# A change to a kernel

A Trainium2 kernel in raw Bass. Each change is traced through the code before it is run; then its result is given, and at the end why.

## The inputs

From the reference program:

~~~python
D_MODEL = 1024
BATCH = 1
SEQ = 512
DEPTH = 1
PLE_DIM = 256
MLA_HEADS = 4
QK_NOPE_DIM = 128
QK_ROPE_DIM = 64
QK_HEAD_DIM = QK_NOPE_DIM + QK_ROPE_DIM
V_HEAD_DIM = 128
Q_LORA_RANK = 256
KV_LORA_RANK = 128
ROPE_THETA = 10000.0
MLA_WIDTH = MLA_HEADS * V_HEAD_DIM
Q_BLOCK = 128
MLSTM_HEADS = 4
MLSTM_HEAD_DIM = 128
MLSTM_WIDTH = MLSTM_HEADS * MLSTM_HEAD_DIM
CONV_WIDTH = 4
CHUNK = 64
D_MIX = MLA_WIDTH + MLSTM_WIDTH
IN_SIZES = (Q_LORA_RANK, KV_LORA_RANK, QK_ROPE_DIM, MLSTM_WIDTH, MLSTM_WIDTH, MLSTM_WIDTH, MLSTM_WIDTH, MLSTM_HEADS, MLSTM_HEADS)
D_IN = sum(IN_SIZES)
D_FF = ((8 * D_MODEL + 3 * 256 - 1) // (3 * 256)) * 256
EPS = 1e-6
DIFF_HEADS = 4
DIFF_HEAD_DIM = 64
DIFF_WIDTH = DIFF_HEADS * 2 * DIFF_HEAD_DIM
FOX_HEADS = 8
FOX_HEAD_DIM = 64
FOX_WIDTH = FOX_HEADS * FOX_HEAD_DIM
MIX_WIDTH = DIFF_WIDTH + FOX_WIDTH
IN_COLS = 3 * DIFF_WIDTH + 3 * FOX_WIDTH + FOX_HEADS
D_FF_2 = 4 * D_MODEL
N_BUCKETS = 32
MAX_DISTANCE = 128
NEG = -1e30
def setup_inputs(seed=0):
    out = dict(first_inputs(seed))
    for name, value in second_inputs(seed + 1).items():
        if name != "x":
            out[name + "_2"] = value
    return out
def setup_inputs(seed=0):
    import zlib
    import numpy as np
    out = dict(_drawn_inputs(seed))
    spreads = {}
    factors = {'q_norm': 4.841,
     'kv_norm': 2.756,
     'conv_b': 14.835,
     'gate_bias_i': 200.0,
     'b_f_2': 48.032,
     'lam_q1_2': 200.0,
     'lam_k1_2': 4.229,
     'lam_q2_2': 120.336,
     'lam_k2_2': 21.592,
     'subln_g_2': 2.743,
     'mlstm_norm': 5.226}
    for name, (base, spread) in spreads.items():
        noise = np.random.default_rng([zlib.crc32(name.encode()), seed]).standard_normal(out[name].shape)
        drawn = base * np.exp(spread * noise) if base else spread * noise
        out[name] = __import__('jax').numpy.asarray(drawn.astype(out[name].dtype))
    for name, factor in factors.items():
        out[name] = (out[name] * factor).astype(out[name].dtype)
    return out
~~~

## The kernel

This version passes the check below. Parts that the changes do not touch are left out, as marked.

~~~python
import math
from contextlib import ExitStack
import numpy as np
import concourse.bass as bass
from concourse import mybir
F32 = mybir.dt.float32
F32R = mybir.dt.float32r
I32 = mybir.dt.int32
ALU = mybir.AluOpType
ACT = mybir.ActivationFunctionType
AXIS_X = mybir.AxisListType.X
P = 128
S = 512
ST = S // P
D = 1024
KD = D // P
# ... lines 17 to 19 left out
ML_H, ML_D, ML_W, TAPS = 4, 128, 512, 4
# ... lines 21 to 42 left out
SLAB = 8
PHASES = [("mv", 4), ("gates1", 1), ("mq", 4), ("mk", 4), ("mo0", 1), ("mo1", 1), ("mo2", 1), ("mo3", 1),
          ("cq0", 1), ("cq1", 1), ("ckv", 1), ("kpe", 1), ("uqpe", 1), ("ukv", 1),
          ("uq", 1), ("out1", KD), ("glu", 2 * KF1), ("down1", 3 * KD), ("proj", 2), ("ple", KD),
          ("dv", 4), ("dq0", 1), ("dk0", 1), ("dq1", 1), ("dk1", 1), ("dq2", 1), ("dk2", 1), ("dq3", 1), ("dk3", 1),
          ("fq0", 1), ("fk0", 1), ("fq1", 1), ("fk1", 1), ("gates2", 1), ("fv", 4),
          ("fq2", 1), ("fk2", 1), ("fq3", 1), ("fk3", 1), ("out2", KD),
          ("up_0", HALF2), ("down_0", 2 * KD), ("up_1", HALF2), ("down_1", 2 * KD)]
GROUP = 4
SLAB0, NSLABS = {}, 0
for _name, _n in PHASES:
    SLAB0[_name] = NSLABS
# ... lines 55 to 72 left out
    _add += _a
ADDS = {name: a for name, _, a in NORMS}
SPLITS = ([f"mv{t}" for t in range(ST)] + [f"mq{h}" for h in range(4)] + [f"mk{h}" for h in range(4)] + ["r"]
          + ["cq0", "cq1", "ckv", "kpe0", "kpe1", "qpe0", "qpe1"] + [f"v{t}" for t in range(ST)]
          + [f"kn{h}" for h in range(4)] + [f"qn{h}" for h in range(4)] + ["p0", "p1"]
          + [f"dv{t}" for t in range(ST)] + ["dq0", "dk0"] + [f"bias{h}" for h in range(4)]
          + ["dq1", "dk1", "dq2", "dk2", "dq3", "dk3", "fq0", "fk0", "fq1", "fk1"]
          + ["ncum"] + [f"fv{t}" for t in range(ST)] + ["fq2", "fk2", "fq3", "fk3"])
SPLIT_NO = {name: n for n, name in enumerate(SPLITS)}
ATTN = ["ml", "mla", "df", "fx"]
HEADS = {"ml": ML_H, "mla": MLA_H, "df": DF_H, "fx": FX_H}
PER_UNIT = {"ml": (2, 1), "mla": (1, 1), "df": (2, 2), "fx": (1, 1)}
# ... lines 85 to 91 stand in the diff
_s = _e = _u = _h = 0
for _name in ATTN:
    SCORE0[_name], EXP0[_name], UNIT0[_name], HEAD0[_name] = _s, _e, _u, _h
    _s += HEADS[_name] * ST * PER_UNIT[_name][0]
    _e += HEADS[_name] * ST * PER_UNIT[_name][1]
    _u += HEADS[_name] * ST
    _h += HEADS[_name]
NEXP = _e
LAG_EXP, LAG_NORM, LAG_T, LAG_LO, LAG_PV = 1, 2, 3, 4, 5
LAG_HEAD = LAG_PV + ST
LAG_TAIL = {"ml": LAG_PV + 1, "mla": LAG_PV + 1, "df": LAG_HEAD + 2, "fx": LAG_PV + 1}
PAIR_START, PAIR_COLS = (0, 3 * P), 11 * P
MIX_HI, MIX_LO, SET = 0, 8, 16
# ... lines 105 to 107 left out
PROB, MO, TMP, SSUM, SQ, RSTD, NTILES = 0, 4, 8, 10, 11, 13, 14
RANK_SQ = (PROB + 3, SQ + 1, MO + 2)
# ... lines 110 to 112 left out
SCORE_BANKS = {"ml": (0, 1, 2, 6), "mla": (0, 1, 2), "df": (0, 1, 2, 6), "fx": (0, 1, 2)}
CTX_BANKS = {"ml": (5,), "mla": (5, 6), "df": (5,), "fx": (5, 6)}
def at(n, it, per):
    return it * per + n
# ... lines 117 to 119 left out
def first_turn(it):
    return isinstance(it, int) and it == 0
def plan_psum(sem):
    uses, freed = {}, {}
    def use(key, bank, full, free, turns=1, step=0):
        uses[key] = (bank, freed.get(bank), full)
        freed[bank] = (free[0], free[1] + (turns - 1) * step)
    def slab(name, n=0):
        return (sem.slab_used, SLAB0[name] + n + 1)
    def split(name):
        return (sem.operand_lo, SPLIT_NO[name] + 1)
    def stat(name, used, value, bank_of=STAT_BANK):
        n = NORM_NO[name]
        use(("stat", name), bank_of, (sem.stat_ready, n + 1), (sem.root_done, n + 1))
        use(("spread", name), bank_of, (sem.spread_ready, n + 1), (used, value))
    def fill(key):
        if key[:2] == "qn":
            filled = slab("uq") if key == "qn3" else (sem.operand_filled, int(key[2]))
            use(key, STAT_BANK, filled, split(key))
        elif key[:2] == "mo":
            use(key, STAT_BANK, slab(key), (sem.gate_in, int(key[2]) + 1))
        else:
            use(key, STAT_BANK, slab(key), (sem.projected, PROJECTED.index(key) + 1))
    def attention(a, tail=None):
# ... lines 144 to 150 left out
        for u in range(HEADS[a] * ST):
            for j in range(per):
# ... lines 153 to 157 left out
                use(("score", a, u, j), SCORE_BANKS[a][(per * u + j) % len(SCORE_BANKS[a])], (sem.score_ready, n + 1), free)
            n = UNIT0[a] + u
            use(("pT", a, u), PT_BANKS[n % 2], (sem.pT_ready, n + 1), (sem.pT_lo, n + 1))
            if u % ST == ST - 1:
                n = HEAD0[a] + u // ST
                free = {"ml": (sem.sq_done, SQ0.get(f"ml{u // ST}", 0) + 1), "df": (sem.ctx_scaled, u // ST + 1)}
                use(("ctx", a, u // ST), CTX_BANKS[a][u // ST % len(CTX_BANKS[a])], (sem.ctx_ready, (UNIT0[a] + u + 1) // 2), free.get(a, (sem.mix_lo, n + 1)))
    use("lambda", 0, (sem.lambda_ready, 1), (sem.lambda_exp, 1))
    for t in range(ST):
        use(f"mv{t}", t, slab("mv", 3), split(f"mv{t}"))
    stat("attn_pre", sem.rstd_copied, 1)
    use("gates1", 4, slab("gates1"), (sem.gate_rows, 2))
    for n, name in enumerate([f"mq{h}" for h in range(4)] + [f"mk{h}" for h in range(4)]):
        use(name, (5, 6, 0, 1, 2, 3, 5, 6)[n], slab(name[:2], int(name[2])), (sem.conv_in, n + 1))
    for h in range(2):
        use(f"mo{h}", h, slab(f"mo{h}"), (sem.gate_in, h + 1))
    use("gate_cols", 4, (sem.gate_cols_ready, 1), (sem.gate_cols_done, 1))
    use("bias", STAT_BANK, (sem.bias_ready, 1), (sem.bias_row, 1))
    attention("ml", 1)
    for n, name in enumerate(("cq0", "cq1", "ckv")):
        use(name, n, slab(name), (sem.rank_copied, n + 1))
    use("kpe", 3, slab("kpe"), (sem.rope_read, 1))
# ... lines 180 to 182 left out
    for n in range(4):
        use(f"qpe{n}", (0, 1, 2, 6)[n], slab("uqpe"), (sem.rope_read, 2 + n // 2))
    for t in range(ST):
        use(f"v{t}", (4, 7, 0, 1)[t], (sem.values_ready, t + 1), split(f"v{t}"))
    for h in range(4):
        use(f"kn{h}", (2, 6, 4, 7)[h], slab("ukv") if h == 3 else (sem.keys_ready, h + 1), split(f"kn{h}"))
    use("qn0", 0, (sem.first_head, 1), split("qn0"))
    attention("mla")
    for i in range(2):
        use(("out1", i), i, (sem.slab_used, SLAB0["out1"] + i + 1), (sem.out_copied, i + 1), 4, 2)
    stat("attn_post", sem.y_scaled, KD)
    stat("ffn_pre", sem.rstd_copied, 2)
    def glu_free(i):
        return (sem.gate_scaled if i % 2 == 0 else sem.up_scaled, i // 2 + 1)
    for i in range(GROUP):
        use(("first", "glu", i), i, (sem.slab_used, SLAB0["glu"] + GROUP), glu_free(i))
    for i in range(4):
        use(("glu", i), (4, 5, 6, 0)[i], (sem.slab_used, SLAB0["glu"] + i + 1), glu_free(i), KF1 // 2, 2)
    for i in range(2):
        use(("down1", i), i, (sem.slab_used, SLAB0["down1"] + 3 * i + 3), (sem.out_copied, KD + i + 1), 4, 2)
# ... lines 203 to 212 stand in the diff
    for n, name in enumerate(("dq0", "dk0", "dq1")):
        use(name, (5, 6, 4)[n], slab(name), (sem.projected, n + 1))
    attention("df", ML_H + 1)
    use("gates2", 0, slab("gates2"), (sem.forget_row, 1))
    for t in range(ST):
        use(f"fv{t}", t + 3, slab("fv", 3), split(f"fv{t}"))
    attention("fx")
    for i in range(2):
        use(("out2", i), i, (sem.slab_used, SLAB0["out2"] + i + 1), (sem.out_copied, 2 * KD + i + 1), 4, 2)
    stat("post_2", sem.y_scaled, 3 * KD)
    stat("mlp_pre_2", sem.rstd_copied, 4)
    for half in range(2):
        if half == 0:
            for i in range(GROUP):
                use(("first", "up", i), (0, 1, 4, 5)[i], (sem.slab_used, SLAB0["up_0"] + GROUP), (sem.relu_done, i + 1))
                if i < 2:
                    use(("second", "up", i), 2 + i, (sem.slab_used, SLAB0["up_0"] + GROUP + i + 1), (sem.relu_done, GROUP + i + 1))
        for i in range(2):
            use(("up", half, i), (6, 0)[i], (sem.slab_used, SLAB0[f"up_{half}"] + i + 1),
                (sem.relu_done, half * HALF2 + i + 1), HALF2 // 2, 2)
        for i in range(2):
            use(("down", half, i), 2 + i, (sem.slab_used, SLAB0[f"down_{half}"] + 2 * i + 2),
                (sem.half_copied if half == 0 else sem.half_added, i + 1), 4, 2)
    stat("mlp_post_2", sem.y_scaled, 4 * KD)
    return uses
class Semaphores:
    def __init__(self, new):
        self.slab_hi = new("slab_hi")
        self.slab_lo = new("slab_lo")
        self.slab_used = new("slab_used")
# ... lines 243 to 257 left out
        self.h_done = new("h_done")
# ... lines 259 to 303 left out
        self.proj_done = new("proj_done")
        self.ple_sigmoid = new("ple_sigmoid")
# ... lines 306 to 328 left out
def build(nc, xT, pT_in, pos_in, cols_in, square_in, onehot_in, relb_in, stream, out):
    scratch = nc.dram_tensor("bias_rows", [DF_H, S], F32, kind="Internal").ap()
    with ExitStack() as ctx:
        def sb(name, shape, dt):
            return ctx.enter_context(nc.sbuf_tensor(name, shape, dt))
# ... lines 334 to 353 left out
        bank = [ctx.enter_context(nc.psum_tensor(f"bank{n}", [P, S], F32)) for n in range(8)]
        ident = square[:, 0]
        ident_r, mask_r, flip_r = (square_r[:, n] for n in range(3))
        def t(n):
            return tiles[:, n]
# ... lines 359 to 362 left out
        sem = Semaphores(lambda name: ctx.enter_context(nc.semaphore(name)))
        uses = plan_psum(sem)
        slab_loaded = [ctx.enter_context(nc.semaphore(f"slab_loaded{n}")) for n in range(2)]
        x_loaded = [ctx.enter_context(nc.semaphore(f"x_loaded{k}")) for k in range(KD)]
        def full(eng, key, it=0, step=0):
            b, _, (filled, value) = uses[key]
            eng.wait_ge(filled, at(value, it, step))
            return bank[b]
# ... lines 371 to 405 left out
        def _(sp):
            def load(n, slot):
                sp.dma_start(raw[:, slot], stream[n]).then_inc(slab_loaded[slot], 16)
# ... lines 409 to 412 left out
            with sp.Fori(1, NSLABS // 2) as it:
                for n in range(2):
                    sp.wait_ge(sem.slab_lo, it * 2 + (n - 1))
                    load(it * 2 + n, n)
            for n in range(NSLABS // 2 * 2, NSLABS):
                sp.wait_ge(sem.slab_lo, n - 1)
                load(n, n % 2)
            for k in range(KD):
                sp.wait_ge(sem.h_done, 4 * KD + k + 1)
# ... lines 422 to 424 left out
        def _(pool):
# ... lines 426 to 443 left out
            for k in range(2):
                pool.dma_start(t(TMP + k), pT_in[k * P:(k + 1) * P, :]).then_inc(sem.p_loaded, 16)
# ... lines 446 to 452 left out
        def _(pe):
            def claim(key):
                b, before, _ = uses[key]
                if before:
                    pe.wait_ge(*before)
                return bank[b]
            def three(o, ws, xs, first, last):
                pe.matmul(o, ws[0], xs[0], start=first, stop=False)
                pe.matmul(o, ws[0], xs[1], start=False, stop=False)
                return pe.matmul(o, ws[1], xs[0], start=False, stop=last)
            def slab(n, slot, blk, width=P):
                return [w[:, slot, blk * P:blk * P + width] for w in (w_hi, w_lo)]
            def arrived(name, n=0, it=0, step=0):
                s = SLAB0[name] + n
                pe.wait_ge(sem.slab_lo, at(s + 1, it, step))
                return s % 2
            def u(k):
                return u_hi[:, k], u_lo[:, k]
# ... lines 471 to 474 left out
            def features(key, slot, blk, xs):
                o = claim(key)
                for k, x in enumerate(xs):
                    last = three(o[:, :], slab(0, slot, blk + k), x, k == 0, k == len(xs) - 1)
                return last
            def tokens(key, name, fresh=None, norm=None):
                for n in range(KD // 2):
                    slot = arrived(name, n)
                    for k in (2 * n, 2 * n + 1):
                        if fresh is not None:
                            u_ready(fresh, k)
                        for i in range(ST):
# ... lines 487 to 489 left out
                            last = three(o[:, :], x, w, k == 0, k == KD - 1)
                            if norm and k == KD - 1 and i == 0:
                                stat(norm)
                    last.then_inc(sem.slab_used, 1)
            def group(keys, name, r, norm=None):
                for n in range(KD // 2):
                    slot = arrived(name, n)
                    for k in (2 * n, 2 * n + 1):
                        u_ready(r, k)
                        for i, key in enumerate(keys):
                            o = claim(key) if k == 0 else bank[uses[key][0]]
                            last = three(o[:, :], slab(0, slot, (k % 2) * GROUP + i), u(k), k == 0, k == KD - 1)
                            if norm and k == KD - 1 and i == 0:
                                stat(norm)
                    last.then_inc(sem.slab_used, 1)
            def stat(name):
                o = claim(("stat", name))
                if name == "cq":
                    pe.wait_ge(sem.sq_done, SQ0[name] + 2)
                    for i in range(ST):
                        for k in range(2):
                            last = pe.matmul(o[:, i:i + 1], t(RANK_SQ[k])[:, i * P:(i + 1) * P], col("one"), start=k == 0, stop=k == 1)
                    last.then_inc(sem.stat_ready, 1)
# ... lines 513 to 518 left out
                for i in range(ST):
                    last = pe.matmul(o[:, i:i + 1], squares[:, i * P:(i + 1) * P], col("one"), start=True, stop=True)
                last.then_inc(sem.stat_ready, 1)
            def spread(name):
# ... lines 523 to 525 left out
                for i in range(ST):
                    last = pe.matmul(o[:, i * P:(i + 1) * P], rstds[:, n, i:i + 1].to_broadcast([P, P]), ident, start=True, stop=True)
                last.then_inc(sem.spread_ready, 1)
            def projection(key):
                features(key, arrived(key), 0, [u(k) for k in range(KD)]).then_inc(sem.slab_used, 1)
            def attention(a, score, values, tail, fill=projection):
                units = HEADS[a] * ST
                for step in range(units + LAG_TAIL[a]):
                    v = step - LAG_PV
                    if 0 <= v < units and v % 2:
# ... lines 536 to 558 left out
                        last = pe.matmul(both, first_w[1], first_x[0], start=False, stop=True)
                        last.then_inc(sem.ctx_ready, 1)
# ... lines 561 to 563 left out
                    if 0 <= v < units:
# ... lines 565 to 568 left out
                        for j in range(i + 1):
                            last = pe.transpose(o[:, j * P:(j + 1) * P], tiles[:, src, j * P:(j + 1) * P], ident)
                        last.then_inc(sem.pT_ready, 1)
# ... lines 572 to 583 left out
            features("gates1", arrived("gates1"), 0, [u(k) for k in range(KD)]).then_inc(sem.slab_used, 1)
            spread("attn_pre")
            for name in ("mq", "mk"):
                for h in range(ML_H):
                    features(f"{name}{h}", arrived(name, h), 0, [u(k) for k in range(KD)]).then_inc(sem.slab_used, 1)
            for h in range(2):
                features(f"mo{h}", arrived(f"mo{h}"), 0, [u(k) for k in range(KD)]).then_inc(sem.slab_used, 1)
            o = claim("gate_cols")
            pe.wait_ge(sem.gate_scanned, 1)
            for n in range(2):
                for i in range(ST):
                    c = (n * ST + i) * ML_H
                    last = pe.transpose(o[:, c:c + ML_H], tiles[0:ML_H, TMP + n, i * P:(i + 1) * P], square[0:ML_H, 0, 0:ML_H])
            last.then_inc(sem.gate_cols_ready, 1)
            pe.wait_ge(sem.onehot_loaded, 32)
            pe.matmul(claim("bias")[0:DF_H, :], rel_bias, onehot, start=True, stop=True).then_inc(sem.bias_ready, 1)
# ... lines 600 to 619 left out
            slot = arrived("uqpe")
            pe.wait_ge(sem.operand_lo, SPLIT_NO["cq1"] + 1)
            for n in range(4):
                last = features(f"qpe{n}", slot, 2 * n, [u(0), u(1)])
            last.then_inc(sem.slab_used, 1)
            slot = arrived("ukv")
            pe.wait_ge(sem.operand_lo, SPLIT_NO["ckv"] + 1)
            for i in range(ST):
                x = [part[:, 2, i * P:(i + 1) * P] for part in (u_hi, u_lo)]
                three(claim(f"v{i}")[:, :], x, slab(0, slot, 4, S), True, True).then_inc(sem.values_ready, 1)
            for h in range(MLA_H):
                features(f"kn{h}", slot, h, [u(2)]).then_inc(sem.slab_used if h == MLA_H - 1 else sem.keys_ready, 1)
            spread("ml3")
            uq = arrived("uq")
            features("qn0", uq, 0, [u(0), u(1)]).then_inc(sem.first_head, 1)
            def mla_fill(key):
                h = int(key[2])
                features(key, uq, 2 * h, [u(0), u(1)]).then_inc(sem.slab_used if h == MLA_H - 1 else sem.operand_filled, 1)
# ... lines 638 to 648 left out
            def output_projection(name, norm, heads):
                pe.wait_ge(sem.mix_lo, heads)
                def turn(it):
                    for i in range(2):
                        slot = arrived(name, i, it, 2)
                        key = (name, i)
                        o = claim(key) if first_turn(it) else bank[uses[key][0]]
                        if not first_turn(it):
                            pe.wait_ge(sem.out_copied, at((0 if name == "out1" else 2 * KD) + i + 1 - 2, it, 2))
                        for k in range(KD):
                            last = three(o[:, :], slab(0, slot, k), pair(MIX_HI + k, MIX_LO + k), k == 0, k == KD - 1)
                        last.then_inc(sem.slab_used, 1)
# ... lines 661 to 663 left out
                stat(norm)
                spread(norm)
            output_projection("out1", "attn_post", 8)
            group([("first", "glu", i) for i in range(GROUP)], "glu", 1, "ffn_pre")
            def glu(it):
                for i in range(4):
                    slot = arrived("glu", i, it, 4)
                    o = claim(("glu", i)) if isinstance(it, int) else bank[uses[("glu", i)][0]]
                    if not isinstance(it, int):
                        pe.wait_ge(sem.gate_scaled if i % 2 == 0 else sem.up_scaled, at(i // 2 + 1 - 2, it, 2))
                    for k in range(KD):
                        last = three(o[:, :], slab(0, slot, k), u(k), k == 0, k == KD - 1)
                        if isinstance(it, int) and i == 0 and k == 0:
                            spread("ffn_pre")
                    last.then_inc(sem.slab_used, 1)
# ... lines 679 to 681 left out
            def down1(it):
                for i in range(2):
                    o = None
                    for n in range(3):
                        slot = arrived("down1", 3 * i + n, it, 6)
                        if n == 0:
                            key = ("down1", i)
                            o = claim(key) if first_turn(it) else bank[uses[key][0]]
                            if not first_turn(it):
                                pe.wait_ge(sem.out_copied, at(KD + i + 1 - 2, it, 2))
                        for k in range(SLAB * n, min(SLAB * n + SLAB, KF1)):
                            if first_turn(it) and i == 0:
                                pe.wait_ge(sem.hidden_lo, k + 1)
                            last = three(o[:, :], slab(0, slot, k % SLAB), pair(k, KF1 + k), k == 0, k == KF1 - 1)
                        last.then_inc(sem.slab_used, 1)
            down1(0)
            with pe.Fori(1, KD // 2) as it:
                down1(it)
            stat("ffn_post")
            pe.wait_ge(sem.operand_lo, SPLIT_NO["p1"] + 1)
            for n in range(2):
                slot = arrived("proj", n)
                for m in range(4):
                    last = features(f"proj{4 * n + m}", slot, 2 * m, [u(6), u(7)])
# ... lines 706 to 724 stand in the diff
                projection(key)
            def df_score(n, h, i):
                w = (i + 1) * P
                if n == 0:
                    pe.wait_ge(sem.operand_lo, SPLIT_NO["bias3"] + 1)
                if i == 0:
                    pe.wait_ge(sem.operand_lo, SPLIT_NO[f"dk{h}"] + 1)
                near = min(w, BIAS_W)
                for j in range(2):
                    rows = slice(j * DF_D, (j + 1) * DF_D)
                    o = claim(("score", "df", n, j))
                    three(o[:, 0:w], pair(QH + h, QL + h, rows, slice(i * P, w)), pair(KH + h, KL + h, rows, slice(0, w)), True, False)
# ... lines 737 to 742 left out
            features("gates2", arrived("gates2"), 0, [u(k) for k in range(KD)]).then_inc(sem.slab_used, 1)
            tokens("fv", "fv")
            def fx_score(n, h, i):
                w = (i + 1) * P
                o = claim(("score", "fx", n, 0))
# ... lines 748 to 752 left out
                three(o[:, 0:w], pair(QH + h // 2, QL + h // 2, rows, slice(i * P, w)),
# ... lines 754 to 758 left out
            attention("fx", fx_score, lambda h, j: pair(VH + j, VL + j, cols_=slice(h // 2 * P, (h // 2 + 1) * P)), False)
            output_projection("out2", "post_2", 20)
            group([("first", "up", i) for i in range(GROUP)], "up_0", 4, "mlp_pre_2")
            for half in range(2):
                first_loop = 0 if half else GROUP // 2
                def up(it, half=half, first_loop=first_loop):
                    for i in range(2):
                        slot = arrived(f"up_{half}", i, it, 2)
                        key = ("second", "up", i) if half == 0 and isinstance(it, int) and it == first_loop else ("up", half, i)
                        o = claim(key) if isinstance(it, int) else bank[uses[key][0]]
                        if not isinstance(it, int):
                            pe.wait_ge(sem.relu_done, at(half * HALF2 + i + 1 - 2, it, 2))
                        for k in range(KD):
                            last = three(o[:, :], slab(0, slot, k), u(k), k == 0, k == KD - 1)
                            if half == 0 and isinstance(it, int) and it == first_loop and i == 0 and k == 0:
                                spread("mlp_pre_2")
                        last.then_inc(sem.slab_used, 1)
# ... lines 776 to 780 left out
                def down(it, half=half):
                    for i in range(2):
                        o = None
                        for n in range(2):
                            slot = arrived(f"down_{half}", 2 * i + n, it, 4)
                            if n == 0:
                                key = ("down", half, i)
                                free = sem.half_copied if half == 0 else sem.half_added
                                o = claim(key) if first_turn(it) else bank[uses[key][0]]
                                if not first_turn(it):
                                    pe.wait_ge(free, at(i + 1 - 2, it, 2))
                            for k in range(SLAB * n, SLAB * n + SLAB):
                                if first_turn(it) and i == 0:
                                    pe.wait_ge(sem.hidden_lo, KF1 + half * HALF2 + k + 1)
                                last = three(o[:, :], slab(0, slot, k % SLAB), pair(k, HALF2 + k), k == 0, k == HALF2 - 1)
                            last.then_inc(sem.slab_used, 1)
# ... lines 797 to 802 left out
        def _(act):
            def slab_hi(s, it=0, step=0):
                s += 1
                if isinstance(it, int) and at(s, it, step) >= NSLABS:
                    return
                act.wait_ge(slab_loaded[s % 2], at((s // 2 + 1) * 16, it, step // 2 * 16))
                if s >= 2:
                    act.wait_ge(sem.slab_used, at(s - 1, it, step))
                nc.scalar.activation(w_hi[:, s % 2], raw[:, s % 2], ACT.Copy).then_inc(sem.slab_hi, 1)
            def operand_hi(name, dst, src, scale=1.0):
                nc.scalar.activation(dst, src, ACT.Copy, scale=scale).then_inc(sem.operand_hi, 1)
            def root(name, width, eps="eps"):
                n = NORM_NO[name]
                o = full(act, ("stat", name))
                nc.scalar.activation(roots[:, n], o[:, 0:ST], ACT.Sqrt, scale=1.0 / width, bias=col(eps)).then_inc(sem.root_done, 1)
            def square_into(name, k, src):
                n = NORM_NO[name]
                if k == 0:
                    if n:
                        act.wait_ge(sem.stat_ready, n)
                    dst = t(SSUM)
                else:
                    if k > 2:
                        act.wait_ge(sem.ssum_done, ADD0[name] + k - 2)
                    dst = t(SQ + k % 2)
# ... lines 828 to 834 stand in the diff
                    if norm:
                        square_into(norm, k, h_sb[:, k])
                    if k % 2:
                        slab_hi(s + k // 2)
                if norm:
                    root(norm, D)
            def rows_of_factors(name):
                nc.scalar.activation(t(RSTD), full(act, ("spread", name))[:, :], ACT.Copy).then_inc(sem.rstd_copied, 1)
            def tokens_hi(name, dst, norm=None):
                if norm:
                    act.wait_ge(sem.rstd_done, NORM_NO[norm] + 1)
                for i in range(ST):
                    operand_hi(None, ar(dst + i), full(act, f"{name}{i}")[:, :], rstds[:, NORM_NO[norm], i:i + 1] if norm else 1.0)
            def attention(a, softmax, head, filled=None):
# ... lines 849 to 851 left out
                for step in range(units + LAG_TAIL[a]):
# ... lines 853 to 859 left out
                    if 0 <= v < units:
                        n = UNIT0[a] + v
                        w = (v % ST + 1) * P
                        o = full(act, ("pT", a, v))
# ... lines 864 to 868 left out
                    if step in FILLS[a] and a != "mla":
                        slab_hi(SLAB0[FILLS[a][step]])
                    head(step)
            def softmax_exp(a):
                def run(n, h, i, j):
# ... lines 874 to 876 left out
                    o = bank[uses[("score", a, n, j)][0]]
# ... lines 878 to 881 left out
            slab_hi(-1)
            nc.scalar.activation(lam_exp[:, :], full(act, "lambda")[:, 0:2], ACT.Exp).then_inc(sem.lambda_exp, 1)
# ... lines 884 to 919 left out
            nc.scalar.activation(bias_rows, full(act, "bias")[0:DF_H, :], ACT.Copy).then_inc(sem.bias_row, 1)
            def ml_filled(key):
# ... lines 922 to 931 left out
                elif key == "mo3":
                    act.wait_ge(sem.bias_stored, 16)
                    for h in range(ML_H):
                        act.wait_ge(sem.gate_in, h + 1)
                        nc.scalar.activation(t(MO + h), t(MO + h), ACT.Sigmoid).then_inc(sem.out_gate, 1)
# ... lines 937 to 943 left out
            def normed_head(a, mix, ctx_first):
                def run(step):
# ... lines 946 to 952 left out
                    if h is not None:
                        act.wait_ge(sem.head_normed, (0 if a == "ml" else ML_H) + h + 1)
                        nc.scalar.activation(ar(MIX_HI + mix + h), t(TMP + 1), ACT.Copy).then_inc(sem.mix_hi, 1)
# ... lines 956 to 989 left out
            def plain_head(a, rows):
                def run(step):
                    if a == "mla" and step == 2:
                        act.wait_ge(sem.head_normed, ML_H)
                        nc.scalar.activation(ar(MIX_HI + 4 + ML_H - 1), t(TMP + 1), ACT.Copy).then_inc(sem.mix_hi, 1)
                    h = at_head(a, step, LAG_HEAD)
                    if h is not None:
                        r, tile = rows(h)
                        nc.scalar.activation(arena[r, MIX_HI + tile], full(act, ("ctx", a, h))[r, :], ACT.Copy).then_inc(sem.mix_hi, 1)
                return run
            attention("mla", softmax_exp("mla"), plain_head("mla", lambda h: (slice(0, P), h)), mla_filled)
            def copy_and_square(name, norm, slabs, it):
                for i in range(2):
                    for n in range(slabs):
                        slab_hi(SLAB0[name] + slabs * i + n, it, 2 * slabs)
                    o = full(act, (name, i), it, 2 * slabs)
                    m = at(i, it, 2)
                    if not first_turn(it):
                        act.wait_ge(sem.ssum_done, at(ADD0[norm] + i, it, 2))
# ... lines 1009 to 1015 left out
            pre_hi(1, lambda k: act.wait_ge(sem.h_done, k + 1), SLAB0["glu"], "ffn_pre", "ffn_pre_norm")
            def glu(it):
                for i in range(4):
                    if not isinstance(it, int) or 4 * it + i > GROUP + 2:
                        slab_hi(SLAB0["glu"] + i, it, 4)
                    m = i // 2
                    if i % 2 == 0:
                        act.wait_ge(sem.gate_scaled, at(m + 1, it, 2))
                        nc.scalar.activation(t(TMP + m), t(TMP + m), ACT.Silu).then_inc(sem.silu_done, 1)
                    else:
                        act.wait_ge(sem.hidden_scaled, at(m + 1, it, 2))
                        nc.scalar.activation(arena[:, at(m, it, 2)], t(SQ + m), ACT.Copy).then_inc(sem.hidden_hi, 1)
                        if first_turn(it):
                            slab_hi(SLAB0["glu"] + GROUP + 1 + m)
            rows_of_factors("ffn_pre")
            slab_hi(SLAB0["glu"] + GROUP)
# ... lines 1032 to 1034 left out
                glu(it)
            nc.scalar.activation(root_table[:, :], col("one"), ACT.Sqrt)
            copy_and_square("down1", "ffn_post", 3, 0)
            act.wait_ge(sem.p_loaded, 32)
            for k in range(2):
                operand_hi(f"p{k}", u_hi[:, 6 + k], t(TMP + k))
            with act.Fori(1, KD // 2) as it:
                copy_and_square("down1", "ffn_post", 3, it)
            root("ffn_post", D)
            for n in range(2):
                slab_hi(SLAB0["proj"] + n)
            def keep_projection(k):
                for n in range(k + 1 if k else 0, min(k + 2, KD)):
# ... lines 1048 to 1063 stand in the diff
            rows_of_factors("pre_2")
            def projected_hi(key):
                n, h = PROJECTED.index(key), int(key[2])
                scale = {"dq": DF_SCALE, "fq": FX_SCALE}.get(key[:2], 1.0)
                act.wait_ge(sem.projected, n + 1)
                operand_hi(key, ar((QH if key[1] == "q" else KH) + h), t(TMP), scale)
            projected_hi("dq0")
            slab_hi(SLAB0["dk0"])
            projected_hi("dk0")
            slab_hi(SLAB0["dq1"])
            act.wait_ge(sem.bias_loaded, 16)
            for b in range(DF_H):
                operand_hi(f"bias{b}", bias_tile(0, b), tiles[:, MO + b, 0:BIAS_W])
# ... lines 1077 to 1081 left out
            slab_hi(SLAB0["gates2"])
# ... lines 1083 to 1087 left out
            for n in range(2):
                slab_hi(SLAB0["fv"] + n)
            act.wait_ge(sem.forget_cum, 1)
            operand_hi("ncum", arena[0:FX_H, ROWS_HI], tiles[0:FX_H, PROB + 3])
            for n in range(2, 4):
                slab_hi(SLAB0["fv"] + n)
            tokens_hi("fv", VH, "pre_2")
            attention("fx", softmax_exp("fx"), plain_head("fx", fx_rows), projected_hi)
# ... lines 1096 to 1100 left out
            pre_hi(4, lambda k: act.wait_ge(sem.h_done, 3 * KD + k + 1), SLAB0["up_0"], "mlp_pre_2", "ln_mlp_pre_2")
            slab_hi(SLAB0["up_0"] + GROUP)
            rows_of_factors("mlp_pre_2")
            for half in range(2):
                first = KF1 + half * HALF2
                def up(it, half=half, first=first):
                    for i in range(2):
                        grouped = half == 0 and isinstance(it, int) and it < GROUP // 2
                        if not (half == 0 and isinstance(it, int) and 2 * it + i <= GROUP + 3):
                            slab_hi(SLAB0[f"up_{half}"] + i, it, 2)
                        act.wait_ge(sem.hidden_scaled, at(first + i + 1, it, 2))
                        nc.scalar.activation(arena[:, at(i, it, 2)], t(SQ + i), ACT.Copy).then_inc(sem.hidden_hi, 1)
# ... lines 1113 to 1119 left out
                def down(it, half=half):
                    for i in range(2):
# ... lines 1122 to 1127 left out
                        else:
                            act.wait_ge(sem.half_added, at(i + 1, it, 2))
                            if not first_turn(it):
                                act.wait_ge(sem.ssum_done, at(ADD0["mlp_post_2"] + i, it, 2))
# ... lines 1132 to 1139 left out
        def _(dve):
# ... lines 1141 to 1153 left out
            def slab_lo(s, it=0, step=0):
                s += 1
                if isinstance(it, int) and at(s, it, step) >= NSLABS:
                    return
                dve.wait_ge(sem.slab_hi, at(s + 1, it, step))
                low(w_lo[:, s % 2], raw[:, s % 2], w_hi[:, s % 2]).then_inc(sem.slab_lo, 1)
# ... lines 1160 to 1167 left out
            def add_square(name, k, it=0, step=0, before=0):
                dve.wait_ge(sem.sq_done, at(SQ0[name] + k + 1, it, step))
                if before or not isinstance(it, int):
                    dve.wait_ge(sem.ssum_done, at(ADD0[name] + before, it, step))
# ... lines 1172 to 1198 left out
            def post_norm(name, gain, then=None):
# ... lines 1200 to 1205 left out
                def scaled(k):
                    if k >= 2:
                        dve.wait_ge(sem.h_done, done + k - 1)
                    stt(t(TMP + k % 2), t(k), col(gain, k), factor[:, :], ALU.mult, ALU.mult).then_inc(sem.y_scaled, 1)
                def added(k):
                    dve.wait_ge(sem.y_scaled, p + k + 1)
                    tt(h_sb[:, k], h_sb[:, k], t(TMP + k % 2), ALU.add).then_inc(sem.h_done, 1)
# ... lines 1213 to 1328 left out
            def rank(key):
                n = ("cq0", "cq1", "ckv").index(key)
                tt(t(PROB + n), full(dve, key)[:, :], t(RSTD), ALU.mult).then_inc(sem.rank_copied, 1)
# ... lines 1332 to 1375 left out
            def ml_normed(h):
# ... lines 1377 to 1379 left out
                tt(t(TMP + 1), t(TMP), t(MO + h), ALU.mult).then_inc(sem.head_normed, 1)
# ... lines 1381 to 1426 left out
            tt(tiles[low_rows, TMP + 1], o[high_rows, :], tiles[high_rows, SIN], ALU.mult).then_inc(sem.rope_read, 1)
            dve.wait_ge(sem.rope_read, 1)
            link(tt(tiles[low_rows, TMP], tiles[low_rows, TMP], tiles[low_rows, TMP + 1], ALU.add))
            tt(tiles[low_rows, TMP], tiles[low_rows, TMP], tiles[low_rows, RSTD], ALU.mult).then_inc(sem.rope_added, 1)
# ... lines 1431 to 1434 left out
            for n in range(2):
# ... lines 1436 to 1438 left out
                tt(t(TMP + 1), swapped[:, :], t(SIN), ALU.mult).then_inc(sem.rope_read, 1)
                dve.wait_ge(sem.rope_read, 2 + n)
                tt(t(TMP), t(TMP), t(TMP + 1), ALU.add).then_inc(sem.rope_added, 1)
# ... lines 1442 to 1450 left out
            def plain_head(a, rows_of):
                def run(step):
# ... lines 1453 to 1457 left out
                    if h is not None:
                        r, tile = rows_of(h)
                        mix_low(a, h, r, tile, bank[uses[("ctx", a, h)][0]][r, :])
                return run
            attention("mla", softmax("mla", one_softmax("mla")), row_maxima("mla"), plain_head("mla", lambda h: (slice(0, P), h)), None, mla_split)
            def sum_squares(name, norm, slabs, it):
                for i in range(2):
                    for n in range(slabs):
                        slab_lo(SLAB0[name] + slabs * i + n, it, 2 * slabs)
                    add_square(norm, i, it, 2, before=1 + i)
# ... lines 1468 to 1473 left out
            def hidden(m, tile, lo, first, it):
                dve.wait_ge(sem.hidden_hi, at(first + tile + 1, it, 2))
                low(arena[:, at(lo + tile, it, 2)], t(SQ + m), arena[:, at(tile, it, 2)]).then_inc(sem.hidden_lo, 1)
            def glu(it):
                for i in range(4):
                    if not isinstance(it, int) or 4 * it + i > GROUP + 2:
                        slab_lo(SLAB0["glu"] + i, it, 4)
                    m = i // 2
                    o = full(dve, ("first", "glu", i) if first_turn(it) else ("glu", i), it, 4)
                    if i % 2 == 0:
                        if not first_turn(it):
                            dve.wait_ge(sem.hidden_lo, at(m - 1, it, 2))
                        tt(t(TMP + m), o[:, :], t(RSTD), ALU.mult).then_inc(sem.gate_scaled, 1)
                    else:
                        tt(t(SQ + m), o[:, :], t(RSTD), ALU.mult).then_inc(sem.up_scaled, 1)
                        dve.wait_ge(sem.up_scaled, at(m + 1, it, 2))
                        dve.wait_ge(sem.silu_done, at(m + 1, it, 2))
                        tt(t(SQ + m), t(SQ + m), t(TMP + m), ALU.mult).then_inc(sem.hidden_scaled, 1)
                        hidden(m, m, KF1, 0, it)
                        if first_turn(it):
                            slab_lo(SLAB0["glu"] + GROUP + 1 + m)
            slab_lo(SLAB0["glu"] + GROUP)
            have_factors(2)
            glu(0)
            glu(1)
            with dve.Fori(2, KF1 // 2) as it:
                glu(it)
            clear_sum("ffn_post")
            sum_squares("down1", "ffn_post", 3, 0)
            for k in range(2):
                operand_lo(f"p{k}", u_lo[:, 6 + k], t(TMP + k), u_hi[:, 6 + k])
            with dve.Fori(1, KD // 2) as it:
                sum_squares("down1", "ffn_post", 3, it)
            inverse_root("ffn_post")
            for n in range(2):
# ... lines 1509 to 1516 stand in the diff
                dve.wait_ge(sem.ple_scaled, m + 1)
                tt(h_sb[:, m], h_sb[:, m], gate, ALU.add).then_inc(sem.h_done, 1)
            for m in range(KD):
                ple(m)
            for k in range(KD):
                pre_lo(k, 3, SLAB0["dv"], "pre_2", "ln_attn_pre_2")
            slab_lo(SLAB0["dq0"])
            tokens_lo("dv", VH, VL, "pre_2")
            have_factors(3)
            def projected(key):
                n = PROJECTED.index(key)
                o = full(dve, key)
                if n:
                    dve.wait_ge(sem.operand_lo, SPLIT_NO[PROJECTED[n - 1]] + 1)
                tt(t(TMP), o[:, :], t(RSTD), ALU.mult).then_inc(sem.projected, 1)
            def projected_lo(key):
# ... lines 1533 to 1535 left out
                operand_lo(key, ar(lo + h), t(TMP), ar(hi + h), scale)
            projected("dq0")
            projected_lo("dq0")
            slab_lo(SLAB0["dk0"])
            projected("dk0")
            projected_lo("dk0")
            slab_lo(SLAB0["dq1"])
# ... lines 1543 to 1551 left out
            def df_head(step):
                h = at_head("df", step, LAG_HEAD)
                if h is not None:
                    o = full(dve, ("ctx", "df", h))
# ... lines 1556 to 1561 left out
                if h is not None:
                    factor = rstd(f"df{h}")
                    stt(t(TMP + 1), t(SQ + h % 2), sub_gain[:, 0:1], factor[:, :], ALU.mult, ALU.mult).then_inc(sem.head_normed, 1)
# ... lines 1565 to 1569 left out
            dve.wait_ge(sem.ctx_ready, UNIT0["fx"] // 2)
# ... lines 1571 to 1599 left out
            for half in range(2):
                first = KF1 + half * HALF2
                def up(it, half=half, first=first):
                    for i in range(2):
# ... lines 1604 to 1613 left out
                        stt(t(TMP + i), o[:, :], 0.0, t(RSTD), ALU.max, ALU.mult).then_inc(sem.relu_done, 1)
                        if not (first_turn(it) and i == 0):
                            hidden(1 - i, i - 1, HALF2, first, it)
                        dve.wait_ge(sem.relu_done, at(n, it, 2))
                        tt(t(SQ + i), t(TMP + i), t(TMP + i), ALU.mult).then_inc(sem.hidden_scaled, 1)
# ... lines 1619 to 1652 left out
def pack(i):
# ... lines 1654 to 1691 left out
    for half in range(2):
        first = half * FF2 // 2
        if half == 0:
            slabs += by_group(i["w_up_2"])
            first = GROUP * P
# ... lines 1697 to 1754 left out
~~~

## The check

Each version is built for the chip and then run in the instruction-level simulator with its race detector on. The run must end, and the outputs must be finite and agree with the reference within bounds. A version can fail by a data race, a semaphore race, a deadlock, NaN or inf, wrong values, a read of memory that it has not written, or a refusal by the build. The simulator fills memory that was never written with NaN and refuses most reads of bytes that still belong to an earlier tile.

## Change 1, to the kernel above

~~~diff
--- before.py
+++ after.py
@@ -85,7 +85,7 @@
 FILLS = {"ml": {0: "mo2", 1: "mo3", 17: "cq0", 18: "cq1", 19: "ckv", 20: "kpe"},
          "mla": {0: "qn1", 2: "qn2", 4: "qn3"},
          "df": {0: "dk1", 1: "dq2", 3: "dk2", 5: "dq3", 7: "dk3", 9: "fq0", 13: "fk0", 17: "fq1", 21: "fk1"},
-         "fx": {0: "fq2", 1: "fk2", 2: "fq3", 3: "fk3"}}
+         "fx": {0: "fq2", 5: "fk2", 10: "fq3", 15: "fk3"}}
 DRAIN = [("ml", step) for step in FILLS["ml"] if step >= HEADS["ml"] * ST]
 PROJECTED = ["dq0", "dk0", "dq1", "dk1", "dq2", "dk2", "dq3", "dk3", "fq0", "fk0", "fq1", "fk1", "fq2", "fk2", "fq3", "fk3"]
 SCORE0, EXP0, UNIT0, HEAD0 = {}, {}, {}, {}
@@ -203,10 +203,8 @@
     stat("ffn_post", sem.y_scaled, 2 * KD)
     for n in range(KD):
         use(f"proj{n}", (2, 3, 4, 5, 6, 0, 1, 2)[n], (sem.slab_used, SLAB0["proj"] + n // 4 + 1), (sem.proj_done, n + 1))
-    for i in range(GROUP):
-        use(("first", "ple", i), 3 + i, (sem.slab_used, SLAB0["ple"] + GROUP), (sem.ple_sigmoid, i + 1))
-    for i in range(2):
-        use(("ple", i), i, (sem.slab_used, SLAB0["ple"] + i + 1), (sem.ple_sigmoid, i + 1), 4, 2)
+    for m in range(KD):
+        use(("ple", m), (3, 4, 5, 6, 0, 1, 3, 4)[m], (sem.slab_used, SLAB0["ple"] + max(GROUP, m + 1)), (sem.ple_sigmoid, m + 1))
     for t in range(ST):
         use(f"dv{t}", t, slab("dv", 3), split(f"dv{t}"))
     stat("pre_2", sem.rstd_copied, 3)
@@ -706,19 +704,9 @@
                     if n == 0 and m == 1:
                         spread("ffn_post")
                 last.then_inc(sem.slab_used, 1)
-            group([("first", "ple", i) for i in range(GROUP)], "ple", 2)
-            def ple(it):
-                for i in range(2):
-                    slot = arrived("ple", i, it, 2)
-                    key = ("ple", i)
-                    o = claim(key) if isinstance(it, int) else bank[uses[key][0]]
-                    if not isinstance(it, int):
-                        pe.wait_ge(sem.ple_sigmoid, at(i + 1 - 2, it, 2))
-                    for k in range(KD):
-                        last = three(o[:, :], slab(0, slot, k), u(k), k == 0, k == KD - 1)
-                    last.then_inc(sem.slab_used, 1)
-            for it in range(GROUP // 2, KD // 2):
-                ple(it)
+            group([("ple", m) for m in range(GROUP)], "ple", 2)
+            for m in range(GROUP, KD):
+                features(("ple", m), arrived("ple", m), 0, [u(k) for k in range(KD)]).then_inc(sem.slab_used, 1)
             tokens("dv", "dv", fresh=3, norm="pre_2")
             spread("pre_2")
             for key in ("dq0", "dk0", "dq1"):
@@ -828,7 +816,7 @@
                 nc.scalar.activation(dst, src, ACT.Square).then_inc(sem.sq_done, 1)
             def pre_hi(r, ready, s, norm=None, gain=None, also=None):
                 for k in range(KD):
-                    if also:
+                    if also and not norm:
                         also(k)
                     ready(k)
                     nc.scalar.activation(u_hi[:, k], h_sb[:, k], ACT.Copy, scale=col(gain, k) if gain else 1.0).then_inc(sem.u_hi, 1)
@@ -1048,16 +1036,13 @@
                     act.wait_ge(sem.y_scaled, KD + n + 1)
                     nc.scalar.activation(t(n), full(act, f"proj{n}")[:, :], ACT.Copy).then_inc(sem.proj_done, 1)
             pre_hi(2, lambda k: act.wait_ge(sem.h_done, KD + k + 1), SLAB0["ple"], also=keep_projection)
-            def ple(it):
-                for i in range(2):
-                    if it >= GROUP // 2:
-                        slab_hi(SLAB0["ple"] + 2 * it + i)
-                    o = full(act, ("first", "ple", 2 * it + i) if it < GROUP // 2 else ("ple", i), it, 0 if it < GROUP // 2 else 2)
-                    if it:
-                        act.wait_ge(sem.h_done, 2 * KD + 2 * it + i - 1)
-                    nc.scalar.activation(t(TMP + i), o[:, :], ACT.Sigmoid).then_inc(sem.ple_sigmoid, 1)
-            for it in range(KD // 2):
-                ple(it)
+            for m in range(KD):
+                if m == 2 or GROUP <= m < KD - 1:
+                    slab_hi(SLAB0["ple"] + max(m + 1, GROUP))
+                o = full(act, ("ple", m))
+                if m >= 2:
+                    act.wait_ge(sem.h_done, 2 * KD + m - 1)
+                nc.scalar.activation(t(TMP + m % 2), o[:, :], ACT.Sigmoid).then_inc(sem.ple_sigmoid, 1)
             pre_hi(3, lambda k: act.wait_ge(sem.h_done, 2 * KD + k + 1), SLAB0["dv"], "pre_2", "ln_attn_pre_2")
             slab_hi(SLAB0["dq0"])
             tokens_hi("dv", VH, "pre_2")
@@ -1509,8 +1494,8 @@
                 slab_lo(SLAB0["proj"] + n)
             post_norm("ffn_post", "ffn_post_norm", lambda k: pre_lo(k, 2, SLAB0["ple"]))
             def ple(m):
-                if m >= GROUP:
-                    slab_lo(SLAB0["ple"] + m)
+                if m == 2 or GROUP <= m < KD - 1:
+                    slab_lo(SLAB0["ple"] + max(m + 1, GROUP))
                 gate = t(TMP + m % 2)
                 dve.wait_ge(sem.ple_sigmoid, m + 1)
                 tt(gate, gate, t(m), ALU.mult).then_inc(sem.ple_scaled, 1)
~~~

### Trace

1. The hunks in order.
   - `FILLS["fx"]`: the steps of `fq2`, `fk2`, `fq3`, `fk3` go from 0, 1, 2, 3 to 0, 5, 10, 15. This touches the slab ring, `STAT_BANK`, `projected`, `operand_hi`/`operand_lo` and `t(TMP)`.
   - `plan_psum`: eight keys `("ple", m)` on banks 3, 4, 5, 6, 0, 1, 3, 4 replace four `first` keys and two rotating keys.
   - PE: `group` takes the new keys, and `features` handles m = 4..7.
   - `pre_hi`: `if also` becomes `if also and not norm`.
   - ACT: a flat loop over m, with `slab_hi` at m = 2, 4, 5, 6.
   - DVE: `slab_lo` at the same m.

2. Attention fills, use before write. `fx_score` takes operands `QH + h // 2`. Head 4 begins at unit 16 and is the first to need tile 2; head 6 begins at unit 24 and needs tile 3. Does each fill come early enough? `fk2` is issued at step 5 and `fk3` at step 15, both before steps 16 and 24. The operand wait of `fx_score` stands in left-out lines and is not altered. Its target would be reached later than before, but every target for a head pair is still issued ahead of that pair.

3. Fill order and counters. The order is still fq2, fk2, fq3, fk3, as in `PHASES`, `SPLITS` and `PROJECTED`. Slabs: ACT's `slab_hi(SLAB0["fk2"])` prepares `fq3`, whose slot was last held by `fq2`. It waits for `slab_used` at the count that `fq2` gives, and that increment comes from PE step 0. At step 15 `slab_hi(SLAB0["fk3"])` prepares the first `out2` slab after `fq3` is used. No slab is skipped or prepared twice.

4. Could the fill scratch be overwritten? `projected` waits for `operand_lo` of the previous key before writing `t(TMP)`. ACT's `projected_hi` waits for `sem.projected` at n + 1, and the low part follows the high part. Spacing the fills apart relaxes that chain. The printed `plain_head` bodies for fx read the context bank and write mix tiles, without `TMP`. The stat bank is freed by `(sem.projected, index + 1)` in the same order, so `fk2` still waits for `fq2`'s read.

5. Step 10 coincides with a context step: v = 10 − 5 = 5 is odd, while the df fills after step 0 all fall on even v. Could this form a cycle? The context matmuls use units already issued, and its bank is 5 or 6. The fill's bank is `STAT_BANK`, released by DVE's read of the step-5 fill. PE at step 10 needs only results for which the engines need no later PE step. The exact order in the left-out lines is not visible, but no printed line adds a backward wait. The question stays closed on what is printed.

6. PSUM handover from proj to ple. `proj0..7` occupy 2, 3, 4, 5, 6, 0, 1, 2. The claims are:
   - ple0, bank 3: `proj_done` 2
   - ple1, bank 4: `proj_done` 3
   - ple2, bank 5: `proj_done` 4
   - ple3, bank 6: `proj_done` 5
   - ple4, bank 0: `proj_done` 6
   - ple5, bank 1: `proj_done` 7
   - ple6, bank 3: `ple_sigmoid` 1
   - ple7, bank 4: `ple_sigmoid` 2

   The old `first` keys used 3 + i, so the group's claims are identical. The Trainium skill's PSUM page makes any two engines on one bank and quadrant a collision. Every reuse here waits for the completion increment of the ACT read that used the bank.

7. Handover from ple to the next users. `dv0` bank 0 waits for `ple_sigmoid` 5, `dv1` bank 1 for 6, `dv2` bank 2 for `proj_done` 8, and `dv3` bank 3 for `ple_sigmoid` 7. `dq0` bank 5 waits for 3, `dk0` bank 6 for 4, `dq1` bank 4 for 8. In `plan_psum` the loop over m runs in PE order, so `freed[3]` and `freed[4]` end on ple6 and ple7. The removed in-loop `ple_sigmoid` wait lay under `not isinstance(it, int)` and never ran.

8. Full counts. The group uses four slabs and increments `slab_used` once each, so ple0..3 are full at `SLAB0["ple"] + 4`, which `max(GROUP, m + 1)` gives. For m = 4, `features` ends at + 5, and for m = 7 at + 8, the phase's KD slabs. `features` accumulates k = 0..7 with `start` at 0 and `stop` at 7, over blocks 0..7 of one slab. The group has already waited for all eight `u` tiles.

9. Slab ring on ACT. `pre_hi(2)` calls `slab_hi` at k = 1, 3, 5, 7, preparing ple slabs 1, 2, 3, 4. The new loop:
   - m = 2: `max(3, 4)` = 4, prepares slab 5 after `slab_used` base + 4.
   - m = 4: argument 5, prepares slab 6 after base + 5.
   - m = 5: argument 6, prepares slab 7 after base + 6.
   - m = 6: argument 7, prepares dv slab 0 after base + 7.
   - m = 7: none.

   The old loop prepared 5, 6, 7, 8 as well. `pre_hi(3)` goes on with dv slab 1.

10. Does moving them deadlock? At m = 2 the wait is for the end of the group, already needed by ple0. At m = 4, PE needs slab 4 and `proj_done` 6, both earlier. At m = 5, PE needs slab 5, which DVE lowers at its m = 2. At m = 6, PE needs slab 6, lowered at DVE m = 4, and `ple_sigmoid` 1. At m = 7, PE needs slab 7, lowered at DVE m = 5 behind ACT's m = 5, and `ple_sigmoid` 2. DVE's lowering at m = 4 needs only ACT's `slab_hi` at m = 4, which precedes its `h_done` wait. SP loads on `slab_lo` n − 1, with numbering unchanged. The chain is acyclic.

11. SBUF around the sigmoid. `t(TMP + m % 2)` at m ≥ 2 waits for `h_done` 2·KD + m − 1, the completed add of m − 2 (m = 2 gives 17, after add 0). For m = 0 and 1, `pre_hi(2)` has waited for `h_done` 16, so post-norm reads of `TMP` are over. DVE multiplies by `t(m)`, filled by `keep_projection`; `ple_sigmoid` comes later on ACT than those increments. `u_hi` is rewritten only after ACT's m = 7 wait for base + 8, when all ple matmuls are done; DVE reaches `pre_lo` for round 3 after `ple_sigmoid` 8.

12. `also and not norm`. The round-2 call passes `also=keep_projection` and no norm, so `also(k)` still runs and `t(0..7)` and `proj_done` 1..8 appear. Rounds 1, 3 and 4 pass norms but no `also`. A round-0 call lies in left-out lines; whether it passes both is not shown. With the printed calls the hunk alters nothing.

13. Weighing. The riskiest new access is ple6 into bank 3 and ple7 into bank 4, while ACT may still be reading early gates; `claim` waiting on `ple_sigmoid` 1 and 2 closes it. The regrouped slabs cover 5 to dv0 exactly, and the spread-out fills stay ahead of heads 4 and 6. The remaining doubt is the unseen round-0 call and the unseen step order in fx. The forecast is that the version passes.

Verdict before the run: it passes the check (chance of passing: 86 in 100).

### Result

The version passed the check.

## Why change 1 passed

A near version failed with a data race:

~~~text
PsumBankConflict: PSUM bank conflict (core 0): PE WRITE(bank0) and the earlier Activation READ(bank0) both use PSUM bank 0, partitions 0-31, and nothing orders them: the earlier instruction is Activation instruction #397 and engine PE is only synchronized with Activation instructions through #396.
Prior Instruction I-6198 : ACT Activation wait:S[h_done]>=19 out=[dt.float32@tiles_set+4096:[[7168, 128], [1, 512]]] in=[dt.float32@bank0_set:[[512, 128], [1, 512]], 0, 1, 0] func=ActivationFunctionType.Sigmoid  update:S[ple_sigmoid]++1
[cut]
~~~

From that version to this one:

~~~diff
--- before.py
+++ after.py
@@ -204,8 +204,6 @@
     for n in range(KD):
         use(f"proj{n}", (2, 3, 4, 5, 6, 0, 1, 2)[n], (sem.slab_used, SLAB0["proj"] + n // 4 + 1), (sem.proj_done, n + 1))
-    for i in range(GROUP):
-        use(("first", "ple", i), 3 + i, (sem.slab_used, SLAB0["ple"] + GROUP), (sem.ple_sigmoid, i + 1))
-    for i in range(2):
-        use(("ple", i), i, (sem.slab_used, SLAB0["ple"] + i + 1), (sem.ple_sigmoid, i + 1), 4, 2)
+    for m in range(KD):
+        use(("ple", m), (3, 4, 5, 6, 0, 1, 3, 4)[m], (sem.slab_used, SLAB0["ple"] + max(GROUP, m + 1)), (sem.ple_sigmoid, m + 1))
     for t in range(ST):
         use(f"dv{t}", t, slab("dv", 3), split(f"dv{t}"))
@@ -707,17 +705,7 @@
                         spread("ffn_post")
                 last.then_inc(sem.slab_used, 1)
-            group([("first", "ple", i) for i in range(GROUP)], "ple", 2)
-            def ple(it):
-                for i in range(2):
-                    slot = arrived("ple", i, it, 2)
-                    key = ("ple", i)
-                    o = claim(key) if isinstance(it, int) else bank[uses[key][0]]
-                    if not isinstance(it, int):
-                        pe.wait_ge(sem.ple_sigmoid, at(i + 1 - 2, it, 2))
-                    for k in range(KD):
-                        last = three(o[:, :], slab(0, slot, k), u(k), k == 0, k == KD - 1)
-                    last.then_inc(sem.slab_used, 1)
-            for it in range(GROUP // 2, KD // 2):
-                ple(it)
+            group([("ple", m) for m in range(GROUP)], "ple", 2)
+            for m in range(GROUP, KD):
+                features(("ple", m), arrived("ple", m), 0, [u(k) for k in range(KD)]).then_inc(sem.slab_used, 1)
             tokens("dv", "dv", fresh=3, norm="pre_2")
             spread("pre_2")
@@ -1049,15 +1037,11 @@
                     nc.scalar.activation(t(n), full(act, f"proj{n}")[:, :], ACT.Copy).then_inc(sem.proj_done, 1)
             pre_hi(2, lambda k: act.wait_ge(sem.h_done, KD + k + 1), SLAB0["ple"], also=keep_projection)
-            def ple(it):
-                for i in range(2):
-                    m = 2 * it + i
-                    if m == 2 or GROUP <= m < KD - 1:
-                        slab_hi(SLAB0["ple"] + max(m + 1, GROUP))
-                    o = full(act, ("first", "ple", 2 * it + i) if it < GROUP // 2 else ("ple", i), it, 0 if it < GROUP // 2 else 2)
-                    if it:
-                        act.wait_ge(sem.h_done, 2 * KD + 2 * it + i - 1)
-                    nc.scalar.activation(t(TMP + i), o[:, :], ACT.Sigmoid).then_inc(sem.ple_sigmoid, 1)
-            for it in range(KD // 2):
-                ple(it)
+            for m in range(KD):
+                if m == 2 or GROUP <= m < KD - 1:
+                    slab_hi(SLAB0["ple"] + max(m + 1, GROUP))
+                o = full(act, ("ple", m))
+                if m >= 2:
+                    act.wait_ge(sem.h_done, 2 * KD + m - 1)
+                nc.scalar.activation(t(TMP + m % 2), o[:, :], ACT.Sigmoid).then_inc(sem.ple_sigmoid, 1)
             pre_hi(3, lambda k: act.wait_ge(sem.h_done, 2 * KD + k + 1), SLAB0["dv"], "pre_2", "ln_attn_pre_2")
             slab_hi(SLAB0["dq0"])
~~~

The riskiest place is a gate bank written again while ACT still reads it. Here `uses` has one key per m, so ple6 (bank 3) and ple7 (bank 4) reach `pe.wait_ge(*before)` with `ple_sigmoid` 1 and 2. Banks 0 and 1 are claimed for gates once, by ple4 and ple5, and `dv0`/`dv1` wait for `ple_sigmoid` 5 and 6.

The near version claimed `("ple", 0)` at m = 4 and again at m = 6. Both claims gave the same wait, `proj_done` 6, since `freed` is fixed at planning; the loop's own `ple_sigmoid` wait never ran on integer trips. The message's ACT read of bank 0 with `h_done>=19` is m = 4 (16 + 4 − 1), so the PE write is m = 6.

The passing kernel had the same stale claim but was protected by slab order: slab 6 was prepared at m = 5, after the m = 4 sigmoid, and DVE lowered it after `ple_sigmoid` 5. The near version prepared slab 6 at m = 4, before that sigmoid. PE was then ordered only through ACT #396, likely that `slab_hi`, with the sigmoid as #397.

The deciding rule comes from the message: PE and ACT on one bank need an order. The Trainium skill's PSUM page calls the overlap a collision error on trn2.

The trace in hindsight. The forecast was right. Step 6 decided it, with step 7 for the next users: its waits for all eight gates recount correctly, and step 13 names ple6 and ple7. Step 7 rightly says the removed wait never ran, though the trace does not name the slab order that had protected the old banks 0 and 1. Steps 2, 5 and 12 rested on left-out lines, as they say; step 4's "without `TMP`" also leans on left-out parts of DVE's `plain_head`. The pass settles, for the simulator, the fx fill order doubted in step 5 and the round-0 call doubted in step 12.

To carry over. When slab preparation moves earlier than a bank's reader, check whether that preparation was what ordered the bank's next write. A key claimed twice in unrolled code repeats its first wait and does not cover its own earlier use.
